# A change to a kernel

A Trainium2 kernel in raw Bass. Each change is traced through the code before it is run; then its result is given, and at the end why.

## The inputs

From the reference program:

~~~python
D_MODEL = 1024
BATCH = 1
SEQ = 256
DEPTH = 2
N_HEADS = 16
HEAD_DIM = D_MODEL // N_HEADS
ROPE_DIM = HEAD_DIM // 4
ROPE_THETA = 500000.0
NSA_KV_HEADS = 4
NSA_GROUP = N_HEADS // NSA_KV_HEADS
CMP_BLOCK = 32
CMP_STRIDE = 16
CMP_HIDDEN = 256
SEL_BLOCK = 64
SEL_TOPK = 16
WINDOW = 512
NSA_Q_CHUNK = 128
NSA_Q_DIM = N_HEADS * HEAD_DIM
NSA_KV_DIM = NSA_KV_HEADS * HEAD_DIM
NSA_IN = NSA_Q_DIM + 6 * NSA_KV_DIM + 3 * N_HEADS
MOBA_BLOCK = 256
MOBA_TOPK = 3
MOBA_Q_CHUNK = 64
D_FF = -(-8 * D_MODEL // (3 * 256)) * 256
ALPHA = (2 * DEPTH) ** 0.25
BETA = (8 * DEPTH) ** -0.25
N_NSA = (DEPTH + 1) // 2
N_MOBA = DEPTH // 2
LN_EPS = 1e-5
LARGE = 1e30
kernel_name = 'hybrid_nsa_moba_deepnorm'
~~~

The reference program's inputs, by name, type and shape:

~~~text
x: float32 [1, 256, 1024]
positions: int32 [1, 256]
nsa_w_in: float32 [1, 1024, 2608]
nsa_w_o: float32 [1, 1024, 1024]
nsa_ck_pos: float32 [1, 32, 64]
nsa_ck_w1: float32 [1, 2048, 256]
nsa_ck_w2: float32 [1, 256, 64]
nsa_cv_pos: float32 [1, 32, 64]
nsa_cv_w1: float32 [1, 2048, 256]
nsa_cv_w2: float32 [1, 256, 64]
moba_w_in: float32 [1, 1024, 3072]
moba_w_o: float32 [1, 1024, 1024]
ffn_wg: float32 [2, 1024, 2816]
ffn_wu: float32 [2, 1024, 2816]
ffn_wd: float32 [2, 2816, 1024]
ln1_g: float32 [2, 1024]
ln1_b: float32 [2, 1024]
ln2_g: float32 [2, 1024]
ln2_b: float32 [2, 1024]
~~~

## The kernel

This version passes the check below. Parts that the changes do not touch are left out, as marked.

~~~python
import math
from contextlib import ExitStack
import numpy as np
import concourse.bass as bass
from concourse import mybir
S = 256
D = 1024
HD = 64
NH = 16
KV = 4
HALF = 2
P = 128
KT = D // P
FF = 2816
FC = 256
NFC = FF // FC
CB = 32
CS = 16
NCMP = (S - CB) // CS + 1
HID = 256
ROPE = HD // 4
THETA = 500000.0
ALPHA = (2 * 2) ** 0.25
EPS = 1e-5
SCALE = HD ** -0.5
NEG = -1e30
UNIT = 2048
RAW = 3
SLOTS = 4
NSA_CHUNKS = 5
MOBA_CHUNKS = 6
U_NSA = 0
U_WO0 = U_NSA + 2 * NSA_CHUNKS
U_FF0 = U_WO0 + 4
U_MOBA = U_FF0 + 3 * NFC
U_WO1 = U_MOBA + 2 * MOBA_CHUNKS
U_FF1 = U_WO1 + 4
UNITS = U_FF1 + 3 * NFC
NSA_JOBS = 16
MOBA_JOBS = 8
JOBS = NSA_JOBS + MOBA_JOBS
def build(nc, x_rows, x_cols, stream, w_gates, w1, w2, cpos, positions, norms, out):
# ... lines 43 to 46 left out
    ALU = mybir.AluOpType
    ACT = mybir.ActivationFunctionType
    AX = mybir.AxisListType
    with ExitStack() as ctx:
        def sb(name, shape, dt=f32):
            return ctx.enter_context(nc.sbuf_tensor(name, shape, dt))
        def sem(name):
            return ctx.enter_context(nc.semaphore(name))
# ... lines 55 to 59 left out
        a_lo = sb("a_lo", [P, HALF, KT, P], f32r)
        kk = sb("kk", [P, 8, S])
        qT = sb("qT", [P, 8, S])
        rows = sb("rows", [P, 2, HALF, 512])
        twice = sb("twice", [P, HALF, 8, 2, HD])
        arena = sb("arena", [P, 8192])
        values = arena[:, 0:2048].rearrange("p (h n) -> p h n", h=HALF)
        probs = arena[:, 3072:4608].rearrange("p (b n) -> p b n", b=2)
        probsT = arena[:, 4608:6144].rearrange("p (b n) -> p b n", b=2)
        silu = arena[:, 6144:6656].rearrange("p (h n) -> p h n", h=HALF)
        h_rows = arena[:, 6656:7168].rearrange("p (h n) -> p h n", h=HALF)
        hid_rep = arena[:, 6656:7168].rearrange("p (m b n) -> p m b n", m=2, b=2)
        e_cmp = arena[:, 7168:7680].rearrange("p (h n c) -> p h n c", h=HALF, c=16)
        e_cmpT = arena[:, 7680:8192].rearrange("p (b h r) -> p b h r", b=2, h=HALF)
        s_cmpT = arena[:, 7680:8192].rearrange("p (b h r) -> p b h r", b=2, h=HALF)
        w1_sb = arena[:, :].rearrange("p (a j n) -> p a j n", a=2, n=HID)
        gain = rows[:, :, :, :].rearrange("p b h n -> p b (h n)")
        h_hi = sb("h_hi", [P, HALF, 2, P], f32r)
        h_lo = sb("h_lo", [P, HALF, 2, P], f32r)
        last_hi = sb("last_hi", [P, HALF, 2, P], f32r)
        last_lo = sb("last_lo", [P, HALF, 2, P], f32r)
        blocks_mem = sb("blocks_mem", [P, 2 * CS * KV * NCMP])
        blocks = blocks_mem[:, :].rearrange("p (t j g n) -> p t j g n", t=2, j=CS, g=KV)
        hid_rows = sb("hid_rows", [P, HID])
        hidT = sb("hidT", [P, 2, 2, KV, 16])
        w2k_sb = sb("w2k_sb", [P, 2, 2, HD])
        w2v_sb = sb("w2v_sb", [P, 2, HD])
        wg_raw = sb("wg_raw", [P, KT, 48])
        wg_hi = sb("wg_hi", [P, KT, 48], f32r)
        wg_lo = sb("wg_lo", [P, KT, 48], f32r)
        cpos_sb = sb("cpos_sb", [P, 2, CS])
        kcz = sb("kcz", [P, KV, 2, 16])
        vcz = blocks_mem[:, 0:1024].rearrange("p (b n d) -> p b n d", b=2, d=HD)
        cmp_stat = sb("cmp_stat", [P, 4, HALF * NH])
        gates = sb("gates", [P, HALF, NH, 3])
        neg_max = sb("neg_max", [P, JOBS, HALF, 2])
        sums = sb("sums", [P, JOBS, HALF, 2])
        coef = sb("coef", [P, JOBS, HALF, 2])
        pos_i = sb("pos_i", [P, HALF], i32)
        pos_f = sb("pos_f", [P, HALF])
        inv = sb("inv", [P, 16])
        phase = sb("phase", [P, 2, 16])
        ang = sb("ang", [P, 3, HALF, 16])
        cos2 = sb("cos2", [P, HALF, 16])
        sin2 = sb("sin2", [P, HALF, 16])
        turn = sb("turn", [P, 2, HALF, 8, 16])
        ident = sb("ident", [P, P])
        ident_b = sb("ident_b", [P, P], bf16)
        causal = sb("causal", [P, 2, P], bf16)
        cmp_mask = sb("cmp_mask", [P, HALF, 16])
        row_ok = sb("row_ok", [P, HALF])
        own_head = sb("own_head", [P, 8])
        bn = sb("bn", [P, 2, 6])
        mean_var = sb("mean_var", [P, 4, HALF, 2])
        var_eps = sb("var_eps", [P, 4, HALF])
        rstd = sb("rstd", [P, 4, HALF])
        minus_half = sb("minus_half", [P, 1])
        warm_in = sb("warm_in", [P, 256], bf16)
        ps = ctx.enter_context(nc.psum_tensor("ps", [P, 8, 512], f32))
        raw_in = [sem(f"raw_in{s}") for s in range(RAW)]
        hi_ready = sem("hi_ready")
        lo_ready = sem("lo_ready")
        w_used = sem("w_used")
        xT_in = [sem(f"xT_in{q}") for q in range(4)]
        piece_in = [sem(f"piece_in{n}") for n in range(3)]
        piece_hi = sem("piece_hi")
        piece_lo = sem("piece_lo")
        warm_in_ready = sem("warm_in_ready")
        warm = sem("warm")
        x_in = sem("x_in")
        small_in = sem("small_in")
        w1_in = sem("w1_in")
        gain_in = sem("gain_in")
        consts = sem("consts")
        a_hi_ready = sem("a_hi_ready")
        a_lo_ready = sem("a_lo_ready")
        wg_hi_ready = sem("wg_hi_ready")
        wg_lo_ready = sem("wg_lo_ready")
        evac = sem("evac")
        roped = sem("roped")
        twice_ready = sem("twice_ready")
        turned = sem("turned")
        set_a = sem("set_a")
        set_v = sem("set_v")
        angles_ready = sem("angles_ready")
        sincos_ready = sem("sincos_ready")
        hid_done = sem("hid_done")
        hid_rows_ready = sem("hid_rows_ready")
        hidT_done = sem("hidT_done")
        hid_ready = sem("hid_ready")
        rep_ready = sem("rep_ready")
        kv_cmp_done = sem("kv_cmp_done")
        kv_cmp_ready = sem("kv_cmp_ready")
        gates_done = sem("gates_done")
        gates_ready = sem("gates_ready")
        gatesT_done = sem("gatesT_done")
        gatesT_ready = sem("gatesT_ready")
        s_cmpT_done = sem("s_cmpT_done")
        s_cmpT_ready = sem("s_cmpT_ready")
        s_cmp_done = sem("s_cmp_done")
        s_cmp_ready = sem("s_cmp_ready")
        e_cmp_ready = sem("e_cmp_ready")
        e_cmp_scaled = sem("e_cmp_scaled")
# ... lines 163 to 189 left out
        SMALL = 6
        A_X, A_O0, A_N0, A_N1, A_O1 = 4, 12, 16, 20, 28
        KC, VC, Q0, Q1, KS, KW, MQ0, MQ1, MK0, MK1 = range(10)
        X_QUARTERS = ((0, 0), (1, 0), (0, 1), (1, 1))
        def nsa_job(i):
            t, branch = i // 2, i % 2
            s = branch * KV + t // 2
            return t, s, (64 * s, 64 * s), branch == 0, branch == 1
        def moba_job(i):
            return i, i, (128 * i, 128 * i + 64), True, True
        NSA = dict(jobs=NSA_JOBS, job=nsa_job, j0=0, a0=A_X, u=U_WO0)
        MOBA = dict(jobs=MOBA_JOBS, job=moba_job, j0=NSA_JOBS, a0=A_N1, u=U_WO1)
        MOBA_BANKS = [0, 2, 0, 2, 6, 6]
        CHUNK_BANKS = ((3, 1), (0, 3))
        AT_ONCE = 4
        TURN_UNITS = 3 * AT_ONCE
        SUM_BANK = [(2, 3, 0, 1), (4, 5, 6, 7)] * 2
        TURN_BANK = [(4, 5, 6, 7), (0, 1, 4, 5)] * 2
        PIECES = (((0, 1), (1, 2), (2, 4)), ((0, 2), (2, 4)))
        WARM_UP = 25
        def open_piece(u, n):
            return 2 * u + n
        def last_piece(u, n):
            return n == len(PIECES[u]) - 1
        acc_flat = ps[:, :, :].rearrange("p b n -> p (b n)")
        x_cols_raw = twice[:, :, :, :, :].rearrange("p h g t d -> p h (g t d)")
        def x_quarter(of, q):
            half, part = X_QUARTERS[q]
            return of[:, half, 512 * part:512 * (part + 1)]
# ... lines 219 to 221 left out
        hT_ps = ps[:, 2, :].rearrange("p (h t r) -> p h t r", h=HALF, t=2)
        def s_bank(b, h):
            return 2 * (1 - b) + h
        def out_ps(t):
            return ps[:, 6 + t % 2, 0:S].rearrange("p (h r) -> p h r", h=HALF)
        win_ps = ps[:, 2:4, :].rearrange("p b (t r) -> p (b t) r", r=S)
        def set_target(k, lo, hi):
            if k in (Q0, Q1, MQ0, MQ1):
                i = k % 2 if k >= MQ0 else k - Q0
                return qT[lo:hi, 4 * i:4 * i + 4, :]
            i = (k - KS) if k < MQ0 else k - MK0
            return kk[lo:hi, 4 * i:4 * i + 4, :]
        @block.sync
        def _(sp):
            def load_x(q):
                sp.dma_start(x_quarter(x_cols_raw, q), x_quarter(x_cols, q)).then_inc(xT_in[q], 16)
            def load_piece(u, n):
                k0, k1 = PIECES[u][n]
                at = slice(512 * k0, 512 * k1)
                landed = raw_in[u] if last_piece(u, n) else piece_in[open_piece(u, n)]
                sp.dma_start(raw[:, u, at], stream[u, :, at]).then_inc(landed, 16)
            load_x(0)
            load_x(1)
            load_piece(0, 2)
            load_x(2)
            load_piece(1, 0)
            load_x(3)
            load_piece(1, 1)
            sp.dma_start(raw[:, 2, :], stream[2]).then_inc(raw_in[2], 16)
            sp.dma_start(pos_i[:, :], positions).then_inc(small_in, 16)
            sp.dma_start(wg_raw[:, :, :], w_gates).then_inc(small_in, 16)
            sp.dma_start(cpos_sb[:, :, :], cpos).then_inc(small_in, 16)
            sp.dma_start(w2k_sb[:, :, 0, :], w2[:, 0, :, :]).then_inc(small_in, 16)
            sp.dma_start(w2k_sb[:, :, 1, :], w2[:, 0, :, :]).then_inc(small_in, 16)
            sp.dma_start(w2v_sb[:, :, :], w2[:, 1, :, :]).then_inc(small_in, 16)
            with sp.Fori(1, UNITS // RAW) as t:
                for s in range(RAW):
                    sp.wait_ge(lo_ready, (t - 1) * RAW + s + 1)
                    unit = stream[bass.ds(t * RAW + s, 1), :, :].rearrange("a p n -> (a p) n")
                    sp.dma_start(raw[:, s, :], unit).then_inc(raw_in[s], 16)
            for part in range(4):
                sp.wait_ge(x_ready, 12 + part + 1)
                half, at = part // 2, slice(512 * (part % 2), 512 * (part % 2 + 1))
                sp.dma_start(out[half, :, at], x[:, half, at]).then_inc(stored, 16)
            sp.wait_ge(stored, 16 * 4)
        @block.gpsimd
        def _(gp):
            steps = [0]
            def link(ins):
                steps[0] += 1
                ins.then_inc(g_step, 1)
                gp.wait_ge(g_step, steps[0])
            nc.gpsimd.memset(minus_half[:, :], -0.5).then_inc(warm, 1)
            freqs = np.power(np.float32(THETA), -np.arange(0, ROPE, 2, dtype=np.float32) / np.float32(ROPE))
            for j in range(ROPE // 2):
                nc.gpsimd.memset(inv[:, j:j + 1], float(freqs[j]))
                nc.gpsimd.memset(inv[:, 8 + j:9 + j], float(freqs[j]))
            nc.gpsimd.memset(phase[:, :, 0:8], 0.0)
            nc.gpsimd.memset(phase[:, 0, 8:16], 0.25)
            nc.gpsimd.memset(phase[:, 1, 8:16], math.pi / 2)
            nc.gpsimd.memset(row_ok[:, :], 1.0)
            nc.gpsimd.memset(own_head[:, :], 1.0)
            nc.gpsimd.memset(causal[:, :, :], 0.0)
            nc.gpsimd.memset(cmp_mask[:, :, :], 0.0)
            nc.gpsimd.memset(hidT[:, :, :, :, :], 0.0)
            nc.gpsimd.memset(kcz[:, :, :, :], 0.0)
            nc.gpsimd.memset(hid_rows[:, :], 0.0)
            nc.gpsimd.memset(ident_b[:, :], 0.0)
            link(nc.gpsimd.memset(ident[:, :], 0.0))
            for m in (ident, ident_b):
                nc.gpsimd.affine_select(out=m[:, :], in_=m[:, :], compare_op=ALU.not_equal, fill=1.0, base=0,
                                        pattern=[[-1, P]], channel_multiplier=1)
            nc.gpsimd.affine_select(out=causal[:, :, :], in_=causal[:, :, :], compare_op=ALU.is_ge, fill=NEG,
                                    base=0, pattern=[[0, 2], [-1, P]], channel_multiplier=1)
            nc.gpsimd.affine_select(out=cmp_mask[:, :, :], in_=cmp_mask[:, :, :], compare_op=ALU.is_ge, fill=NEG,
                                    base=1 - CB, pattern=[[P, HALF], [-CS, 16]], channel_multiplier=1)
            nc.gpsimd.affine_select(out=row_ok[:, :], in_=row_ok[:, :], compare_op=ALU.is_ge, fill=0.0,
                                    base=1 - CB, pattern=[[P, HALF]], channel_multiplier=1)
            link(nc.gpsimd.affine_select(out=own_head[:, :], in_=own_head[:, :], compare_op=ALU.is_ge, fill=0.0,
                                         base=0, pattern=[[-16, 8]], channel_multiplier=1))
            nc.gpsimd.affine_select(out=own_head[:, :], in_=own_head[:, :], compare_op=ALU.is_ge, fill=0.0,
                                    base=15, pattern=[[16, 8]], channel_multiplier=-1).then_inc(consts, 1)
            def load_gain(l):
                gp.dma_start(gain[:, 0, :], norms[l, 0:1, :].to_broadcast([P, D])).then_inc(gain_in, 16)
                gp.dma_start(gain[:, 1, :], norms[l, 1:2, :].to_broadcast([P, D])).then_inc(gain_in, 16)
            def roots(l):
                for half in range(HALF):
                    gp.wait_ge(var_ready, 2 * l + half + 1)
                    nc.gpsimd.tensor_tensor(rstd[:, l, half:half + 1], var_eps[:, l, half:half + 1],
                                            minus_half[:, :], ALU.pow).then_inc(rstd_ready, 1)
            def rows_done(sets, doubled):
                gp.wait_ge(turned, sets)
                gp.wait_ge(twice_ready, doubled)
            rows_done(Q1 + 1, 2)
            load_gain(0)
            roots(0)
            gp.wait_ge(x_ready, 4)
            load_gain(1)
            roots(1)
            rows_done(MK1 + 1, 2)
            load_gain(2)
            roots(2)
            gp.wait_ge(x_ready, 12)
            load_gain(3)
            roots(3)
        @block.scalar
        def _(act):
            units = [0]
            def copy(dst, src, scale=1.0):
                return nc.scalar.activation(dst, src, ACT.Copy, scale=scale)
            def round_unit(u, later=0):
                act.wait_ge(raw_in[u % RAW], 16 * TURN_UNITS // RAW * later + 16 * (u // RAW + 1))
                if u >= SLOTS:
                    act.wait_ge(w_used, TURN_UNITS * later + (u - SLOTS + 1))
                copy(w_hi[:, u % SLOTS, :], raw[:, u % RAW, :]).then_inc(hi_ready, 1)
            def round_to(end):
                for u in range(units[0], end):
                    round_unit(u)
                units[0] = max(units[0], end)
            def write_twice(b, lo, hi):
                for t in range(2):
                    last = copy(twice[:, :, lo:hi, t, :],
                                rows[:, b, :, HD * lo:HD * hi].rearrange("p h (g d) -> p h g d", d=HD))
                return last
            def copy_set(k):
                act.wait_ge(turned, k + 1)
                copy(set_target(k, 0, HD), (win_ps if k == KW else set_ps)[0:HD]).then_inc(set_a, 1)
            for n in range(2):
                at = slice(512 * n, 512 * (n + 1))
                act.dma_start(raw[:, 0, at], stream[0, :, at]).then_inc(piece_in[n], 16)
            act.wait_ge(warm, 1)
            copy(cmp_stat[:, 3, 0:1], minus_half[:, :])
            def x_hi(q):
                act.wait_ge(xT_in[q], 16)
                copy(x_quarter(a_hi_flat, q), x_quarter(x_cols_raw, q)).then_inc(a_hi_ready, 1)
            def part_hi(u, n):
                k0, k1 = PIECES[u][n]
                at = slice(512 * k0, 512 * k1)
                if last_piece(u, n):
                    act.wait_ge(raw_in[u], 16)
                else:
                    act.wait_ge(piece_in[open_piece(u, n)], 16)
                copy(w_hi[:, u, at], raw[:, u, at]).then_inc(hi_ready if last_piece(u, n) else piece_hi, 1)
# ... lines 365 to 377 left out
            def load_w1(piece):
                at = slice(CS // 2 * (piece % 2), CS // 2 * (piece % 2 + 1))
                act.dma_start(w1_sb[:, piece // 2, at], w1[:, piece // 2, at]).then_inc(w1_in, 16)
            load_w1(0)
# ... lines 382 to 411 left out
            for kv in range(2):
                at = slice(HD * kv, HD * kv + KV * NCMP)
                last = nc.scalar.activation(hid_rows[at, :], ps[at, 6, 0:HID], ACT.Gelu_apprx_tanh)
            last.then_inc(hid_rows_ready, 1)
# ... lines 416 to 433 left out
            def attend(jobs, job, j0, a0, u, evacuate_values):
                def exp(i):
# ... lines 436 to 439 left out
                    for half in range(HALF):
                        keys = P * (half + 1)
                        for h in range(2):
                            at = 2 * P * half + h * keys
                            last = nc.scalar.activation(probs[:, b, at:at + keys],
                                                        ps[:, s_bank(b, h), P * half:P * half + keys], ACT.Exp,
                                                        bias=neg_max[:, j0 + i, half, h:h + 1],
                                                        accum_out=sums[:, j0 + i, half, h:h + 1])
                    last.then_inc(p_ready, 1)
                def outputs_hi(i):
                    act.wait_ge(pv_done, j0 + i + 1)
                    t = job(i)[0]
                    copy(a_hi[:, :, t, :], out_ps(t)).then_inc(a_hi_ready, 1)
# ... lines 453 to 470 left out
            def norm_hi(l, u):
                round_to(u + 2 if l % 2 == 0 else u + 3)
                for half in range(HALF):
                    for part in range(2):
                        act.wait_ge(xT_done, 4 * l + 2 * half + part + 1)
                        copy(a_hi[:, half, 4 * part:4 * part + 4, :],
                             ps[:, TURN_BANK[l][2 * half + part], :].rearrange("p (k r) -> p k r", k=4)
                             ).then_inc(a_hi_ready, 1)
                    if half == 0:
                        round_to(u + 4)
            def ffn(u0, c0):
                def silu_of(c, whole):
                    act.wait_ge(w_used, whole)
                    nc.scalar.activation(silu[:, :, :], ps[:, 0:2, 0:FC], ACT.Silu).then_inc(silu_ready, 1)
                def silu_half(half, bank):
                    return nc.scalar.activation(silu[:, half, :], ps[:, bank, 0:FC], ACT.Silu)
                def hidden_hi(c, hi=h_hi):
                    act.wait_ge(hT_done, c0 + c + 1)
                    copy(hi[:, :, :, :], hT_ps).then_inc(h_hi_ready, 1)
# ... lines 490 to 516 left out
            def nsa_values():
                act.wait_ge(w_used, U_WO0)
                copy(values[:, :, 0:512], ps[:, 6:8, :]).then_inc(evac, 1)
            def moba_values(n):
                act.wait_ge(w_used, U_MOBA + 2 * (4 + n) + 2)
                copy(values[:, :, 512 * n:512 * (n + 1)], ps[:, 6:8, :]).then_inc(evac, 1)
# ... lines 523 to 545 left out
        def _(dve):
            steps = [0]
            units = [0]
            def link(ins):
                steps[0] += 1
                ins.then_inc(v_step, 1)
                dve.wait_ge(v_step, steps[0])
            def step(ins):
                steps[0] += 1
                ins.then_inc(v_step, 1)
                return steps[0]
            def minus(dst, a, b):
                return nc.vector.tensor_tensor(dst, a, b, ALU.subtract)
            def rest_of_unit(u, later=0):
                dve.wait_ge(hi_ready, TURN_UNITS * later + (u + 1))
                minus(w_lo[:, u % SLOTS, :], raw[:, u % RAW, :], w_hi[:, u % SLOTS, :].bitcast(f32)).then_inc(lo_ready, 1)
            def rest_to(end):
                for u in range(units[0], end):
                    rest_of_unit(u)
                units[0] = max(units[0], end)
            def rotate(b, chunks, count, heads):
                dve.wait_ge(evac, chunks)
                r = rows[:, b, :, 0:heads * HD].rearrange("p h (n d) -> p h n d", d=HD)
                t, u = turn[:, 0, :, 0:heads, :], turn[:, 1, :, 0:heads, :]
                def wide(table, lo, hi):
                    return table[:, :, lo:hi].unsqueeze(2).to_broadcast([P, HALF, heads, hi - lo])
                nc.vector.tensor_tensor(t, r[:, :, :, 0:16], wide(cos2, 0, 16), ALU.mult)
                nc.vector.tensor_tensor(u[:, :, :, 0:8], r[:, :, :, 8:16], wide(sin2, 0, 8), ALU.mult)
                link(nc.vector.tensor_tensor(u[:, :, :, 8:16], r[:, :, :, 0:8], wide(sin2, 8, 16), ALU.mult))
                nc.vector.tensor_tensor(r[:, :, :, 0:16], t, u, ALU.add).then_inc(roped, 1)
                dve.wait_ge(roped, count)
            def copy_set(k):
                dve.wait_ge(turned, k + 1)
                nc.vector.tensor_copy(set_target(k, HD, P), (win_ps if k == KW else set_ps)[HD:P]).then_inc(set_v, 1)
            def x_lo(q):
                dve.wait_ge(a_hi_ready, q + 1)
                minus(x_quarter(a_lo_flat, q), x_quarter(x_cols_raw, q),
                      x_quarter(a_hi_flat, q).bitcast(f32)).then_inc(a_lo_ready, 1)
            def part_lo(u, n):
                k0, k1 = PIECES[u][n]
                at = slice(512 * k0, 512 * k1)
                if last_piece(u, n):
                    dve.wait_ge(hi_ready, u + 1)
                else:
                    dve.wait_ge(piece_hi, open_piece(u, n) + 1)
                minus(w_lo[:, u, at], raw[:, u, at],
                      w_hi[:, u, at].bitcast(f32)).then_inc(lo_ready if last_piece(u, n) else piece_lo, 1)
            nc.vector.memset(warm_in[:, :], 1.0).then_inc(warm_in_ready, 1)
            x_lo(0)
            part_lo(0, 0)
# ... lines 596 to 605 left out
            dve.wait_ge(consts, 1)
            link(nc.vector.tensor_copy(pos_f[:, :], pos_i[:, :]))
            link(nc.vector.tensor_tensor(ang[:, 0], pos_f[:, :].unsqueeze(2).to_broadcast([P, HALF, 16]),
                                         inv[:, :].unsqueeze(1).to_broadcast([P, HALF, 16]), ALU.mult))
            link(nc.vector.scalar_tensor_tensor(ang[:, 1], ang[:, 0], 1.0 / (2 * math.pi),
                                                phase[:, 0:1, :].to_broadcast([P, HALF, 16]), ALU.mult, ALU.add))
            ROUND = 1.5 * 2.0 ** 23
            link(nc.vector.tensor_scalar(ang[:, 1], ang[:, 1], ROUND, None, ALU.add))
            link(nc.vector.tensor_scalar(ang[:, 1], ang[:, 1], ROUND, None, ALU.subtract))
            C1 = 6.28125
            C2 = float(np.floor((2 * math.pi - C1) * 2 ** 20) / 2 ** 20)
            C3 = 2 * math.pi - C1 - C2
            for part in (C1, C2, C3):
                link(nc.vector.scalar_tensor_tensor(ang[:, 0], ang[:, 1], -part, ang[:, 0], ALU.mult, ALU.add))
            link(nc.vector.tensor_tensor(ang[:, 0], ang[:, 0], phase[:, 1:2, :].to_broadcast([P, HALF, 16]), ALU.add))
            LIMIT = 3.1415925
            nc.vector.tensor_scalar(ang[:, 1], ang[:, 0], LIMIT, -LIMIT, ALU.min, ALU.max).then_inc(angles_ready, 1)
# ... lines 623 to 628 left out
            nc.vector.tensor_scalar(sin2[:, :, 0:8], ang[:, 2, :, 0:8], -1.0, None, ALU.mult)
            link(nc.vector.tensor_copy(sin2[:, :, 8:16], ang[:, 2, :, 0:8]))
            rotate(0, 1, 1, KV)
            rest_to(5)
            for kv, k in ((0, KC), (1, VC)):
                dve.wait_ge(turned, k + 1)
                for part in range(2):
                    lo = HD * part
                    src = ps[lo:lo + HD, 4 + 2 * kv:6 + 2 * kv, :].rearrange("p b (g n j) -> p j (b g) n", n=16, j=CS)
                    last = nc.vector.tensor_tensor(
                        blocks[lo:lo + HD, kv, :, :, :], src[:, :, :, part:part + NCMP],
# ... lines 640 to 668 left out
            dve.wait_ge(s_cmp_done, 1)
            link(nc.vector.tensor_tensor(
                e_cmp[:, :, :, :], ps[:, 1, :].rearrange("p (h n c) -> p h n c", h=HALF, c=16),
                cmp_mask[:, :, :].unsqueeze(2).to_broadcast([P, HALF, NH, 16]), ALU.add))
            rotate(1, 4, 4, 8)
            link(nc.vector.tensor_reduce(cmp_stat[:, 0, :].rearrange("p (h n) -> p h n", h=HALF), e_cmp, AX.X, ALU.max))
            minus(e_cmp, e_cmp, cmp_stat[:, 0, :].rearrange("p (h n) -> p h n", h=HALF).unsqueeze(3)
                  .to_broadcast([P, HALF, NH, 16])).then_inc(s_cmp_ready, 1)
            dve.wait_ge(e_cmp_ready, 1)
            link(nc.vector.tensor_reduce(cmp_stat[:, 1, :].rearrange("p (h n) -> p h n", h=HALF), e_cmp, AX.X, ALU.add))
            link(nc.vector.reciprocal(cmp_stat[:, 2, :], cmp_stat[:, 1, :]))
            dve.wait_ge(gates_ready, 1)
            by_head = cmp_stat[:, 2:4, :].rearrange("p s (h n) -> p s h n", h=HALF)
            link(nc.vector.tensor_tensor(by_head[:, 1], by_head[:, 0], gates[:, :, :, 0], ALU.mult))
            link(nc.vector.tensor_tensor(by_head[:, 0], by_head[:, 1],
                                         row_ok[:, :].unsqueeze(2).to_broadcast([P, HALF, NH]), ALU.mult))
            nc.vector.tensor_tensor(e_cmp[:, :, :, :], e_cmp[:, :, :, :], by_head[:, 0].unsqueeze(3).to_broadcast([P, HALF, NH, 16]),
# ... lines 686 to 688 left out
            def attend(jobs, job, j0, a0, u):
                def row_maxima(i):
                    b = i % 2
                    dve.wait_ge(s_ready, j0 + i + 1)
                    for half in range(HALF):
                        keys = P * (half + 1)
                        last = nc.vector.tensor_reduce(
                            neg_max[:, j0 + i, half, :],
                            ps[:, s_bank(b, 0):s_bank(b, 1) + 1, P * half:P * half + keys], AX.X, ALU.max, negate=True)
                    last.then_inc(max_ready, 1)
                def scale_probs(i):
                    dve.wait_ge(p_ready, j0 + i + 1)
                    link(nc.vector.reciprocal(coef[:, j0 + i, :, :], sums[:, j0 + i, :, :]))
                    for half in range(HALF):
                        keys = P * (half + 1)
                        for h in range(2):
                            at = slice(2 * P * half + h * keys, 2 * P * half + (h + 1) * keys)
                            one_over_sum = coef[:, j0 + i, half, h:h + 1]
                            if j0 == 0:
# ... lines 708 to 714 left out
                def outputs_lo(i):
                    t = job(i)[0]
                    dve.wait_ge(a_hi_ready, a0 + t + 1)
                    minus(a_lo[:, :, t, :], out_ps(t), a_hi[:, :, t, :].bitcast(f32)).then_inc(a_lo_ready, 1)
# ... lines 719 to 738 left out
            def norm(l, u, a0):
                def quarter_sums(half, part):
                    if half == 1 and (part == 1 or l % 2 == 0):
                        dve.wait_ge(w_used, u - 1 + part)
                    else:
                        dve.wait_ge(sums_done, 5 * (l // 2) + 2 * (l % 2) + 2 * half + part + 1)
                def add_residual(half, part):
                    at = slice(512 * part, 512 * (part + 1))
                    quarter_sums(half, part)
                    return step(nc.vector.scalar_tensor_tensor(x[:, half, at], x[:, half, at], ALPHA,
                                                               ps[:, SUM_BANK[l][2 * half + part], :], ALU.mult, ALU.add))
                def quarter_statistics(half, part):
                    dve.wait_ge(v_step, add_residual(half, part))
                    return step(nc.vector.bn_stats(bn[:, part, :], x[:, half, 512 * part:512 * (part + 1)]))
                def last_quarter_statistics(half):
                    dve.wait_ge(v_step, quarter_statistics(half, 1))
                    aggregated = step(nc.vector.bn_aggr(mean_var[:, l, half, :], bn[:, :, :].rearrange("p a b -> p (a b)")))
                    dve.wait_ge(v_step, aggregated)
                    nc.vector.tensor_scalar(var_eps[:, l, half:half + 1], mean_var[:, l, half, 1:2],
                                            EPS, None, ALU.add).then_inc(var_ready, 1)
                def finish(half):
                    for part in range(2):
                        at = slice(512 * part, 512 * (part + 1))
                        last = step(nc.vector.scalar_tensor_tensor(x[:, half, at], x[:, half, at], mean_var[:, l, half, 0:1],
                                                                   gain[:, 0, at], ALU.subtract, ALU.mult))
                    dve.wait_ge(rstd_ready, 2 * l + half + 1)
                    dve.wait_ge(v_step, last)
                    for part in range(2):
                        at = slice(512 * part, 512 * (part + 1))
                        nc.vector.scalar_tensor_tensor(x[:, half, at], x[:, half, at], rstd[:, l, half:half + 1],
                                                       gain[:, 1, at], ALU.mult, ALU.add).then_inc(x_ready, 1)
                def columns_lo(half, part):
                    dve.wait_ge(a_hi_ready, a0 + 2 * half + part + 1)
                    minus(a_lo[:, half, 4 * part:4 * part + 4, :],
                          ps[:, TURN_BANK[l][2 * half + part], :].rearrange("p (k r) -> p k r", k=4),
                          a_hi[:, half, 4 * part:4 * part + 4, :].bitcast(f32)).then_inc(a_lo_ready, 1)
# ... lines 775 to 794 left out
                def hidden(c):
                    dve.wait_ge(silu_ready, c0 + c + 1)
                    nc.vector.tensor_tensor(h_rows[:, :, :], silu[:, :, :], ps[:, 0:2, FC:2 * FC],
                                            ALU.mult).then_inc(h_ready, 1)
                def hidden_lo(c, hi=h_hi, lo=h_lo):
                    dve.wait_ge(h_hi_ready, c0 + c + 1)
                    minus(lo[:, :, :, :], hT_ps, hi[:, :, :, :].bitcast(f32)).then_inc(h_lo_ready, 1)
                def hidden_half(half, bank):
                    return nc.vector.tensor_tensor(h_rows[:, half, :], silu[:, half, :], ps[:, bank, FC:2 * FC], ALU.mult)
# ... lines 804 to 847 left out
            norm(3, UNITS, None)
        @block.tensor
        def _(pe):
            def product(dst, hi, lo, m_hi, m_lo, start, stop):
                nc.tensor.matmul(dst, hi, m_hi, start=start, stop=False)
                nc.tensor.matmul(dst, hi, m_lo, start=False, stop=False)
                return nc.tensor.matmul(dst, lo, m_hi, start=False, stop=stop)
            def rows_by_weights(u, unit, half, bank, tiles=range(4)):
                s = u % SLOTS
                for k in tiles:
                    at = slice(512 * k, 512 * (k + 1))
                    kt = 4 * unit + k
                    last = product(ps[:, bank, :], a_hi[:, half, kt, :], a_lo[:, half, kt, :],
                                   w_hi[:, s, at], w_lo[:, s, at], start=kt == 0, stop=kt == KT - 1)
                return last
            def one_unit(u, unit, banks, halves=(0, 1), count=None):
                pe.wait_ge(lo_ready, (u if count is None else count) + unit + 1)
                for half in halves:
                    last = rows_by_weights(u + unit, unit, half, banks[half])
                if 1 in halves:
                    last.then_inc(w_used, 1)
            def chunk(u, banks, count=None):
                for unit in range(2):
                    one_unit(u, unit, banks, count=count)
            def turn_x(l, half):
                for part in range(2):
                    pe.wait_ge(x_ready, 4 * l + 2 * half + part + 1)
                    for k in range(4 * part, 4 * part + 4):
                        at = 512 * TURN_BANK[l][2 * half] + P * k
                        last = nc.tensor.transpose(acc_flat[:, at:at + P], x[:, half, P * k:P * (k + 1)], ident[:, :])
                    last.then_inc(xT_done, 1)
            def first_chunk(u, ready, l, banks, next_bank):
# ... lines 880 to 894 left out
            def set_free(k):
                if k > Q0:
                    pe.wait_ge(set_a, k - 2)
                pe.wait_ge(set_v, k)
            def turn_rows(k, b):
                for t in range(4):
                    for half in range(HALF):
                        last = nc.tensor.transpose(set_ps[:, t, P * half:P * (half + 1)],
                                                   rows[:, b, half, P * t:P * (t + 1)], ident[:, :])
                last.then_inc(turned, 1)
            def turn_twice(g0, dst):
                for g in range(KV):
                    for half in range(HALF):
                        last = nc.tensor.transpose(dst[:, g, P * half:P * (half + 1)],
                                                   twice[:, half, g0 + g, :, :].rearrange("p t d -> p (t d)"), ident[:, :])
                last.then_inc(turned, 1)
            pe.wait_ge(warm_in_ready, 1)
            for _ in range(WARM_UP):
                nc.tensor.matmul(ps[:, 7, 0:256], warm_in[:, 0:P], warm_in[:, :], start=True, stop=True)
            for u in range(2):
                for n, (k0, k1) in enumerate(PIECES[u]):
# ... lines 916 to 941 left out
            for half in range(HALF):
                last = nc.tensor.transpose(ps[:, 7, 48 * half:48 * (half + 1)], hid_rows[0:48, P * half:P * (half + 1)],
                                           ident[0:48, 0:48])
            last.then_inc(gates_done, 1)
            one_unit(4, 1, (0, 1))
            pe.wait_ge(w1_in, 16 * 4)
            for j in range(CS):
                for kv in range(2):
                    last = nc.tensor.matmul(ps[HD * kv:HD * kv + KV * NCMP, 6, 0:HID],
                                            blocks[:, kv, j, :, :].rearrange("p g n -> p (g n)"), w1_sb[:, kv, j, :],
                                            start=j == 0, stop=j == CS - 1)
# ... lines 953 to 959 left out
            for m in range(2):
                last = nc.tensor.transpose(ps[:, 6, HID + P * m:HID + P * (m + 1)],
                                           hid_rows[:, P * m:P * (m + 1)], ident[:, :])
            last.then_inc(hidT_done, 1)
            one_unit(6, 0, (2, 3), halves=(1,))
            pe.wait_ge(rep_ready, 1)
            pe.wait_ge(evac, 3)
            for m in range(2):
                nc.tensor.matmul(ps[:, 1, 0:64], w2k_sb[:, m, :, :].rearrange("p t d -> p (t d)"),
                                 hidT[:, m, 0, :, :].rearrange("p g n -> p (g n)"), start=m == 0, stop=m == 1)
            for hb in range(2):
                for m in range(2):
                    last = nc.tensor.matmul(ps[:, 1, 64 * (hb + 1):64 * (hb + 2)], hid_rep[:, m, hb, :], w2v_sb[:, m, :],
                                            start=m == 0, stop=m == 1)
            last.then_inc(kv_cmp_done, 1)
            one_unit(6, 1, (2, 3), halves=(0,))
            pe.wait_ge(set_a, 2)
            pe.wait_ge(set_v, Q1 + 1)
            pe.wait_ge(kv_cmp_ready, 1)
            for t in range(8):
                on, at = 32 * (t % 4), S * (t // 4)
                last = nc.tensor.matmul(ps[on:on + 32, 0, at:at + S], kcz[:, t // 2, :, :].rearrange("p t n -> p (t n)"),
                                        qT[:, t, :], start=True, stop=True)
            last.then_inc(s_cmpT_done, 1)
            one_unit(6, 1, (2, 3), halves=(1,))
            pe.wait_ge(s_cmpT_ready, 1)
            for half in range(HALF):
                for b in range(2):
                    at = 256 * half + P * b
                    last = nc.tensor.transpose(ps[:, 1, at:at + P], s_cmpT[:, b, half, :], ident[:, :])
            last.then_inc(s_cmp_done, 1)
            pe.wait_ge(gates_ready, 1)
            one_unit(8, 0, (6, 7))
            pe.wait_ge(twice_ready, 2)
            turn_twice(0, set_ps)
            pe.wait_ge(evac, 4)
            turn_twice(4, win_ps)
            def scores(job, j0, i):
                q, k = job(i)[:2]
                b = i % 2
                if j0 + i >= 2:
                    pe.wait_ge(p_ready, j0 + i - 1)
                for half in range(HALF):
                    keys = P * (half + 1)
                    for h in range(2):
                        on = slice(HD * h, HD * (h + 1))
                        nc.tensor.matmul(ps[:, s_bank(b, h), P * half:P * half + keys], qT[on, q, P * half:P * (half + 1)],
                                         kk[on, k, 0:keys], start=half == 0, stop=False)
                for h in range(2):
                    diagonal = ps[:, s_bank(b, h), :].rearrange("p (c k) -> p c k", k=S)[:, :, 0:P]
                    last = nc.tensor.matmul(diagonal, ident_b[:, :], causal[:, :, :], start=False, stop=True)
                last.then_inc(s_ready, 1)
            def turn_probs(i_all):
                b = i_all % 2
                pe.wait_ge(p_scaled, i_all + 1)
                if i_all > 0:
                    pe.wait_ge(pT_ready_a, i_all)
                    pe.wait_ge(pT_ready_v, i_all)
                for h in range(2):
                    for half in range(HALF):
                        at = 256 * half + h * P * (half + 1)
                        nc.tensor.transpose(acc_flat[:, 2048 + P * (2 * h + half):2048 + P * (2 * h + half + 1)],
                                            probs[:, b, at:at + P], ident[:, :])
                for h in range(2):
                    at = 256 + h * S + P
                    last = nc.tensor.transpose(acc_flat[:, 2560 + P * h:2560 + P * (h + 1)], probs[:, b, at:at + P], ident[:, :])
                last.then_inc(pT_done, 1)
            def weigh_values(job, j0, i, a0):
                t, _, cols, first, last_one = job(i)
                b = i % 2
                pe.wait_ge(pT_ready_a, j0 + i + 1)
                pe.wait_ge(pT_ready_v, j0 + i + 1)
                if t >= 2 and first:
                    pe.wait_ge(a_lo_ready, a0 + t - 1)
                dst = ps[:, 6 + t % 2, 0:S]
                if j0 == 0 and first:
                    nc.tensor.matmul(dst, vcz[:, t // 4, 2 * (t % 4):2 * (t % 4) + 2, :].rearrange("p n d -> p (n d)"),
                                     e_cmpT[:, t // 4, :, :].rearrange("p h r -> p (h r)"), start=True, stop=False)
                for h in range(2):
                    nc.tensor.matmul(dst[HD * h:HD * (h + 1)], values[:, 0, cols[h]:cols[h] + HD],
                                     probsT[:, b, S * h:S * (h + 1)], start=j0 > 0, stop=False)
                for h in range(2):
                    last = nc.tensor.matmul(dst[HD * h:HD * (h + 1), P:S], values[:, 1, cols[h]:cols[h] + HD],
                                            probsT[:, b, 512 + P * h:512 + P * (h + 1)], start=False, stop=last_one)
                last.then_inc(pv_done, 1)
            def attend(jobs, job, j0, a0, u):
                for i in range(jobs):
                    if i + 2 < jobs:
                        scores(job, j0, i + 2)
                    else:
                        c = i - (jobs - 2)
                        if c == 0:
                            pe.wait_ge(a_lo_ready, a0 + 4)
                            pe.wait_ge(p_ready, j0 + jobs - 1)
                        pe.wait_ge(lo_ready, u + c + 1)
                        rows_by_weights(u + c, 0, 0, SUM_BANK[0][c])
# ... lines 1056 to 1063 left out
            def output_weights(u, a0, l):
                for unit in range(2, 4):
                    pe.wait_ge(lo_ready, u + unit + 1)
                    pe.wait_ge(a_lo_ready, a0 + 7)
                    rows_by_weights(u + unit, 1, 0, SUM_BANK[l][unit - 2], tiles=range(3))
                    pe.wait_ge(a_lo_ready, a0 + 8)
                    rows_by_weights(u + unit, 1, 0, SUM_BANK[l][unit - 2], tiles=range(3, 4)).then_inc(sums_done, 1)
                for unit in range(4):
                    if unit == 2:
                        turn_x(l, 0)
                    rows_by_weights(u + unit, unit // 2, 1, SUM_BANK[l][2 + unit % 2]).then_inc(w_used, 1)
            def ffn(u0, c0, ready, l):
                def down_part(s, half, k, hi, lo, start, stop, c):
                    at = slice(1024 * k + 512 * c, 1024 * k + 512 * (c + 1))
                    return product(ps[:, 4 + 2 * half + c, :], hi[:, half, k, :], lo[:, half, k, :],
                                   w_hi[:, s, at], w_lo[:, s, at], start=start, stop=stop)
                def down(s, start):
                    for half in range(HALF):
                        for k in range(2):
                            for c in range(2):
                                last = down_part(s, half, k, h_hi, h_lo, start and k == 0, False, c)
                    last.then_inc(w_used, 1)
                def turn_hidden(c):
                    pe.wait_ge(h_ready, c0 + c + 1)
                    for half in range(HALF):
                        for t in range(2):
                            last = nc.tensor.transpose(hT_ps[:, half, t, :], h_rows[:, half, P * t:P * (t + 1)], ident[:, :])
                    last.then_inc(hT_done, 1)
                def step(c, at, later):
                    chunk(at - 1, (0, 1), count=later + (at - 1))
                    pe.wait_ge(h_lo_ready, c0 + c)
                    pe.wait_ge(lo_ready, later + (at + 2))
                    down((at + 1) % SLOTS, False)
                    turn_hidden(c)
                first_chunk(u0, ready, l, CHUNK_BANKS[0], CHUNK_BANKS[1][0])
# ... lines 1099 to 1106 left out
                pe.wait_ge(lo_ready, u0 + 5)
                down((u0 + 4) % SLOTS, True)
                turn_hidden(1)
                with pe.Fori(0, (NFC - 3) // AT_ONCE) as t:
# ... lines 1111 to 1117 left out
                for cols in range(2):
                    down_part(s_before, 0, 0, h_hi, h_lo, False, False, cols)
                turn_hidden(c)
                for cols in range(2):
                    down_part(s_before, 0, 1, h_hi, h_lo, False, False, cols)
                pe.wait_ge(h_lo_ready, c0 + NFC)
                pe.wait_ge(lo_ready, u0 + 3 * NFC)
                for cols in range(2):
                    for k in range(2):
                        last = down_part(s_last, 0, k, last_hi, last_lo, False, k == 1, cols)
                    last.then_inc(sums_done, 1)
                for k in range(2):
                    for cols in range(2):
                        last = down_part(s_before, 1, k, h_hi, h_lo, False, False, cols)
                last.then_inc(w_used, 1)
                for cols in range(2):
                    if cols == 1 and l + 1 < 3:
                        turn_x(l + 1, 0)
                    for k in range(2):
                        last = down_part(s_last, 1, k, last_hi, last_lo, False, k == 1, cols)
                    last.then_inc(sums_done if cols == 0 else w_used, 1)
            one_unit(8, 1, (6, 7), halves=(0,))
            pe.wait_ge(e_cmp_scaled, 1)
            for hb in range(2):
                for half in range(HALF):
                    at = P * (2 * hb + half)
                    last = nc.tensor.transpose(ps[:, 1, at:at + P],
                                               e_cmp[:, half, 8 * hb:8 * hb + 8, :].rearrange("p n c -> p (n c)"), ident[:, :])
            last.then_inc(e_cmpT_done, 1)
            pe.wait_ge(set_a, KW - 1)
# ... lines 1148 to 1177 left out
def _unit(block):
    return block.reshape(-1, P, block.shape[-1]).transpose(1, 0, 2).reshape(P, -1)
def _columns(w, lo, hi):
    return [_unit(w[512 * i:512 * (i + 1), lo:hi]) for i in range(2)]
def _output(w):
    cols = [_columns(w, 512 * c, 512 * (c + 1)) for c in range(2)]
    return [cols[c][tiles] for tiles in range(2) for c in range(2)]
def _network(wg, wu, wd):
    units = []
    for c in range(NFC):
        at = slice(FC * c, FC * (c + 1))
        units += _columns(np.concatenate([wg[:, at], wu[:, at]], axis=1), 0, 2 * FC)
        if c > 0:
            units.append(_unit(wd[FC * (c - 1):FC * c]))
    units.append(_unit(wd[FC * (NFC - 1):]))
    return units
def kernel(x, positions, nsa_w_in, nsa_w_o, nsa_ck_pos, nsa_ck_w1, nsa_ck_w2, nsa_cv_pos, nsa_cv_w1, nsa_cv_w2,
# ... lines 1195 to 1198 left out
    w_in, w_moba = a["nsa_w_in"][0], a["moba_w_in"][0]
    kv = NH * HD
    part = [w_in[:, kv + 256 * i:kv + 256 * (i + 1)] for i in range(6)]
    chunks = [np.concatenate([part[0], part[1]], axis=1), w_in[:, 0:512], w_in[:, 512:1024],
# ... lines 1203 to 1210 left out
    def halves(w):
        return w.reshape(2, CS, HD, -1).transpose(0, 2, 1, 3).reshape(P, CS, -1)
    rows = a["x"][0].reshape(HALF, P, D)
    arrays = {
        "x_rows": rows.transpose(1, 0, 2),
        "x_cols": rows.reshape(HALF, P, KT, P).transpose(3, 0, 2, 1).reshape(P, HALF, KT * P),
        "stream": np.stack(units),
        "w_gates": w_in[:, kv + 6 * KV * HD:].reshape(KT, P, 3 * NH).transpose(1, 0, 2),
        "w1": np.stack([halves(a["nsa_ck_w1"][0]), halves(a["nsa_cv_w1"][0])], axis=1),
        "w2": np.stack([a[n][0].reshape(2, P, HD).transpose(1, 0, 2) for n in ("nsa_ck_w2", "nsa_cv_w2")], axis=1),
        "cpos": np.stack([a[n][0].reshape(2, CS, HD).transpose(0, 2, 1).reshape(P, CS)
                          for n in ("nsa_ck_pos", "nsa_cv_pos")], axis=1),
        "positions": a["positions"][0].reshape(HALF, P).transpose(1, 0),
        "norms": np.stack([np.stack([a[f"ln{i}_{p}"][l] for p in "gb"]) for l in range(2) for i in (1, 2)]),
    }
    nc = bacc.Bacc("TRN2", target_bir_lowering=False, num_devices=1)
    ins = {}
    for name, value in arrays.items():
        arrays[name] = np.ascontiguousarray(value)
        ins[name] = nc.dram_tensor(name, arrays[name].shape, mybir.dt.from_np(arrays[name].dtype),
                                   kind="ExternalInput").ap()
    out = nc.dram_tensor("out", [HALF, P, D], mybir.dt.float32, kind="ExternalOutput").ap()
# ... lines 1233 to 1237 left out
~~~

## The check

Each version is built for the chip and then run in the instruction-level simulator with its race detector on. The run must end, and the outputs must be finite and agree with the reference within bounds. A version can fail by a data race, a semaphore race, a deadlock, NaN or inf, wrong values, a read of memory that it has not written, or a refusal by the build. The simulator fills memory that was never written with NaN and refuses most reads of bytes that still belong to an earlier tile.

## Change 1, to the kernel above

~~~diff
--- before.py
+++ after.py
@@ -104,8 +104,8 @@
         sin2 = sb("sin2", [P, HALF, 16])
         turn = sb("turn", [P, 2, HALF, 8, 16])
         ident = sb("ident", [P, P])
-        ident_b = sb("ident_b", [P, P], bf16)
-        causal = sb("causal", [P, 2, P], bf16)
+        ident_b = sb("ident_b", [P, 2, P], bf16)
+        causal = sb("causal", [P, 2, 2, P], bf16)
         cmp_mask = sb("cmp_mask", [P, HALF, 16])
         row_ok = sb("row_ok", [P, HALF])
         own_head = sb("own_head", [P, 8])
@@ -114,7 +114,7 @@
         var_eps = sb("var_eps", [P, 4, HALF])
         rstd = sb("rstd", [P, 4, HALF])
         minus_half = sb("minus_half", [P, 1])
-        warm_in = sb("warm_in", [P, 256], bf16)
+        warm_in = kk[:, 0, 0:P].bitcast(bf16)
         ps = ctx.enter_context(nc.psum_tensor("ps", [P, 8, 512], f32))
         raw_in = [sem(f"raw_in{s}") for s in range(RAW)]
         hi_ready = sem("hi_ready")
@@ -281,18 +281,23 @@
             nc.gpsimd.memset(phase[:, 1, 8:16], math.pi / 2)
             nc.gpsimd.memset(row_ok[:, :], 1.0)
             nc.gpsimd.memset(own_head[:, :], 1.0)
-            nc.gpsimd.memset(causal[:, :, :], 0.0)
+            nc.gpsimd.memset(causal[:, :, :, :], 0.0)
             nc.gpsimd.memset(cmp_mask[:, :, :], 0.0)
             nc.gpsimd.memset(hidT[:, :, :, :, :], 0.0)
             nc.gpsimd.memset(kcz[:, :, :, :], 0.0)
             nc.gpsimd.memset(hid_rows[:, :], 0.0)
-            nc.gpsimd.memset(ident_b[:, :], 0.0)
+            nc.gpsimd.memset(ident_b[:, :, :], 0.0)
             link(nc.gpsimd.memset(ident[:, :], 0.0))
-            for m in (ident, ident_b):
-                nc.gpsimd.affine_select(out=m[:, :], in_=m[:, :], compare_op=ALU.not_equal, fill=1.0, base=0,
-                                        pattern=[[-1, P]], channel_multiplier=1)
-            nc.gpsimd.affine_select(out=causal[:, :, :], in_=causal[:, :, :], compare_op=ALU.is_ge, fill=NEG,
-                                    base=0, pattern=[[0, 2], [-1, P]], channel_multiplier=1)
+            link(nc.gpsimd.affine_select(out=ident[:, :], in_=ident[:, :], compare_op=ALU.not_equal, fill=1.0, base=0,
+                                         pattern=[[-1, P]], channel_multiplier=1))
+            for h in range(2):
+                on = slice(HD * h, HD * (h + 1))
+                link(nc.gpsimd.affine_select(out=ident_b[on, :, :], in_=ident_b[on, :, :], compare_op=ALU.not_equal, fill=1.0,
+                                             base=0, pattern=[[HD, 2], [-1, P]], channel_multiplier=1))
+            for h in range(2):
+                on = slice(HD * h, HD * (h + 1))
+                link(nc.gpsimd.affine_select(out=causal[on, :, :, :], in_=causal[on, :, :, :], compare_op=ALU.is_ge, fill=NEG,
+                                             base=0, pattern=[[HD, 2], [0, 2], [-1, P]], channel_multiplier=1))
             nc.gpsimd.affine_select(out=cmp_mask[:, :, :], in_=cmp_mask[:, :, :], compare_op=ALU.is_ge, fill=NEG,
                                     base=1 - CB, pattern=[[P, HALF], [-CS, 16]], channel_multiplier=1)
             nc.gpsimd.affine_select(out=row_ok[:, :], in_=row_ok[:, :], compare_op=ALU.is_ge, fill=0.0,
@@ -1005,9 +1010,11 @@
                         on = slice(HD * h, HD * (h + 1))
                         nc.tensor.matmul(ps[:, s_bank(b, h), P * half:P * half + keys], qT[on, q, P * half:P * (half + 1)],
                                          kk[on, k, 0:keys], start=half == 0, stop=False)
-                for h in range(2):
-                    diagonal = ps[:, s_bank(b, h), :].rearrange("p (c k) -> p c k", k=S)[:, :, 0:P]
-                    last = nc.tensor.matmul(diagonal, ident_b[:, :], causal[:, :, :], start=False, stop=True)
+                for n in range(2):
+                    for h in range(2):
+                        on = slice(HD * h, HD * (h + 1))
+                        diagonal = ps[:, s_bank(b, h), :].rearrange("p (c k) -> p c k", k=S)[:, :, 0:P]
+                        last = nc.tensor.matmul(diagonal, ident_b[on, n, :], causal[on, n, :, :], start=False, stop=n == 1)
                 last.then_inc(s_ready, 1)
             def turn_probs(i_all):
                 b = i_all % 2
~~~

### Trace

1. The hunks, in order.
 - Hunk 1: `ident_b` goes from `[P, P]` to `[P, 2, P]` bf16, and `causal` from `[P, 2, P]` to `[P, 2, 2, P]` bf16.
 - Hunk 2: `warm_in` stops being a tensor and becomes `kk[:, 0, 0:P].bitcast(bf16)`, a view of SBUF that belongs to `kk`.
 - Hunk 3: the GpSimd memsets take the new ranks. The loop over `(ident, ident_b)` becomes one linked select on `ident`, two on halves of `ident_b` and two on halves of `causal`. This touches semaphore `g_step`.
 - Hunk 4: in the PE's `scores`, two full-height mask matmuls become four of 64 rows each, into banks `s_bank(b, 0)` and `s_bank(b, 1)`. `s_ready` is still incremented on the last.

2. Space. Per partition, `ident_b` goes from 256 to 512 bytes, `causal` from 512 to 1024, and `warm_in` loses 512. The net growth is 256 bytes.
 The printed tensors add up as follows:
 - `a_lo`, `kk`, `qT`, `rows`, `twice`: 5 x 8192 = 40960; `arena` 32768; the four `h_*`/`last_*` tensors 8192; `blocks_mem` 7680.
 - `hid_rows`, `hidT`, `w2k_sb`: 3072; `w2v_sb` 512; the three `wg_*` 4608; `cpos_sb` 128; `kcz`, `cmp_stat` 1024; `gates` 384; `neg_max`, `sums`, `coef` 1152.
 - `turn` 2048; `ident` 512; the remaining tables and statistics (`pos_*`, `inv`, `phase`, `ang`, `cos2`, `sin2`, `cmp_mask`, `row_ok`, `own_head`, `bn`, `mean_var`, `var_eps`, `rstd`, `minus_half`) 1180.
 - Old `ident_b`, `causal`, `warm_in`: 1280.
 The sum is 105500 before the change. Lines 55 to 59 are left out. The used names `raw` (3 x 2048 x 4 = 24576), `w_hi` and `w_lo` (4 x 2048 x 4 = 32768 each), `x` and `a_hi` (8192 each) would add 106496, giving 211996 before and 212252 after. The Trainium skill's SBUF page puts usable space at about 208 KiB, which is 212992. About 740 bytes would remain, enough for modest padding of the small tensors. The hidden sizes are inferred, so a small doubt stays.

3. The view `warm_in`. `kk` is `[P, 8, S]` fp32, so `kk[:, 0, 0:P]` is 128 words, or 512 bytes, which reads as 256 bf16 elements. The users are `nc.vector.memset(warm_in[:, :], 1.0)`, `warm_in[:, 0:P]` and `warm_in[:, :]`, and the matmul output `ps[:, 7, 0:256]` has 256 columns. The shapes match if `bitcast` scales the last dimension. The printed uses of `bitcast` only go between f32r and f32, so the scaling is not shown, but it is the plain meaning of the call.

4. Do the warm-up bytes clash with the real `kk`? The first printed writer of `kk` is `copy_set(KS)`: `set_target` gives `kk[lo:hi, 0:4, :]`. Both copies follow `wait_ge(turned, k + 1)`, which is 5 for KS = 4. `turned` is incremented by PE transposes that come after the 25 warm-up matmuls in PE program order. The Trainium skill's TensorE page says matmuls complete in program order, and a transpose is one of them. So at `turned >= 5` all warm-up reads are over. The memset itself comes before `warm_in_ready`, which the PE awaits before the first warm-up, so memset, read and overwrite form one chain for ScalarE and VectorE alike.

5. Is a fp32 reader of `kk` exposed to the bf16 ones? The printed reader is `kk[on, k, 0:keys]` in `scores`. The two copies together write partitions 0 to 63 and 64 to 127 of the whole set, covering slot 0 columns 0 to 255. The visible tail has `pe.wait_ge(set_a, KW - 1)`, with more waits beyond in lines that are left out and unchanged. No old bytes survive there.

6. The GpSimd chain. `link(memset(ident))` used to stand before every select and still does. GpSimd's queue is strict FIFO per Q7 core, and each select reads and writes its own partitions, so each core rereads only bytes it wrote itself. The five new links raise `steps` from 1 to 6 before `cmp_mask`. `link` on `own_head` then waits for 7. Each wait names its own count, and the whole GpSimd block is printed with no absolute use of `g_step`. `consts` still comes at the end, later than before but after every mask select has been awaited.

7. Contents of `ident_b`. For half h, row p' in 0..63, block n, column j, the affine value is p' + 64n - j, with 1 filled where it is 0. Row p' = 0: n = 0 has its 1 at j = 0, n = 1 at j = 64. Row 63: j = 63 and j = 127. This assumes that the channel counts from the operand's first partition.
 For h = 1, if the channel were absolute, row 64 would give 64 + 64n - j: n = 0 lands at j = 64, and n = 1 at j = 128, which does not exist. The odd head would then lose its mask in rows 0 to 63, giving finite wrong values. Which holds? The Trainium skill does not say for this instruction. The old selects all started at partition 0, so they do not settle it. An instruction carries a start address and a count of active channels, and VectorE state is described as counted from the start partition, which favours the relative reading. This remains the main uncertainty.

8. Contents of `causal` under the relative reading: value p' + 64n - j >= 0 keeps 0, otherwise NEG. Summing `ident_b[on, n, :].T @ causal[on, n]` over n puts causal row 64n + p' at output row 64n + p'. Output row 0 gets NEG for j >= 1; row 64 (n = 1, p' = 0) for j >= 65; row 127 never. The other block adds zeros, as 0 times a finite NEG is zero. This equals the old product exactly. Pattern `[[HD, 2], [0, 2], [-1, P]]` matches the `[64, 2, 2, 128]` operand, with three free dimensions within a four-dimension form.

9. The mask matmuls. Stationary `ident_b[on, n, :]` is 64 x 128, moving `causal[on, n, :, :]` is 64 x (2 x 128), and the output is 128 x 2 x 128: 256 columns in one bank. Do two row tiles meet in one bank? h = 0 uses rows 0 to 63 and bank `s_bank(b, 0)`, h = 1 rows 64 to 127 and `s_bank(b, 1)`; for b = 0 these are banks 2 and 3, for b = 1 banks 0 and 1. The score matmuls use the same row halves for the same banks. So each bank sees one row tile within a job, and the row-tile collision the PSUM page warns of does not arise here.

10. Accumulation. Per bank, `start=half == 0` clears the bits and writes columns 0:128, then half 1 writes 128:384. The diagonal names 0:128 and 256:384, both already set, so both mask matmuls add. `stop` moves to n = 1, the last matmul of each bank. `s_ready` rides on n = 1, h = 1, and PE completion order covers the h = 0 bank. Jobs 0 and 8 use banks 2 and 3, job 15 banks 0 and 1; the `p_ready` wait is untouched.

11. Other readers of the old names: no printed line indexes `ident_b` or `causal` in the old rank. Part of the PE block is left out (lines 916 to 941 and others) and cannot be checked.

12. Weighing. No order or value fault follows from the printed lines. The riskiest new access is `warm_in` inside `kk`, closed by `wait_ge(turned, k + 1)` in both `copy_set` functions. What remains is channel numbering at partition 64 (wrong values if absolute) and the tight SBUF total. The forecast is a pass.

Verdict before the run: it passes the check (chance of passing: 83 in 100).

### Result

The version passed the check. It also gave the right result on a Trainium2 chip.

## Why change 1 passed

A near version failed with a data race:

~~~text
PsumBankConflict: PSUM bank conflict (core 0): PE WRITE(ps) and the earlier PE WRITE(ps) both use PSUM bank 2, partitions 0-31, and nothing orders them: the earlier instruction is PE instruction #388 and engine PE is only synchronized with PE instructions through #367. PSUM collision: two Tensor Engine matmuls from different row tiles (stationary operands at SBUF partitions 0 and 64, tiling mode 64x128) write the same PSUM bank quadrant (partitions 0-127 and 0-127) without ordering. The PE array runs different row tiles of one tiling mode concurrently; on trn2 this is NRT error 1004 (PSUM_COLLISION) at 4 or more fp32 columns per matmul and silently wrong sums at 1-2 columns.
[cut]
~~~

From that version to this one (the hunks that bear on the fault; one other is left out):

~~~diff
--- before.py
+++ after.py
@@ -105,6 +105,6 @@
         turn = sb("turn", [P, 2, HALF, 8, 16])
         ident = sb("ident", [P, P])
-        ident_b = sb("ident_b", [P, P], bf16)
-        causal = sb("causal", [P, 2, P], bf16)
+        ident_b = sb("ident_b", [P, 2, P], bf16)
+        causal = sb("causal", [P, 2, 2, P], bf16)
         cmp_mask = sb("cmp_mask", [P, HALF, 16])
         row_ok = sb("row_ok", [P, HALF])
@@ -282,16 +282,21 @@
             nc.gpsimd.memset(row_ok[:, :], 1.0)
             nc.gpsimd.memset(own_head[:, :], 1.0)
-            nc.gpsimd.memset(causal[:, :, :], 0.0)
+            nc.gpsimd.memset(causal[:, :, :, :], 0.0)
             nc.gpsimd.memset(cmp_mask[:, :, :], 0.0)
             nc.gpsimd.memset(hidT[:, :, :, :, :], 0.0)
             nc.gpsimd.memset(kcz[:, :, :, :], 0.0)
             nc.gpsimd.memset(hid_rows[:, :], 0.0)
-            nc.gpsimd.memset(ident_b[:, :], 0.0)
+            nc.gpsimd.memset(ident_b[:, :, :], 0.0)
             link(nc.gpsimd.memset(ident[:, :], 0.0))
-            for m in (ident, ident_b):
-                nc.gpsimd.affine_select(out=m[:, :], in_=m[:, :], compare_op=ALU.not_equal, fill=1.0, base=0,
-                                        pattern=[[-1, P]], channel_multiplier=1)
-            nc.gpsimd.affine_select(out=causal[:, :, :], in_=causal[:, :, :], compare_op=ALU.is_ge, fill=NEG,
-                                    base=0, pattern=[[0, 2], [-1, P]], channel_multiplier=1)
+            link(nc.gpsimd.affine_select(out=ident[:, :], in_=ident[:, :], compare_op=ALU.not_equal, fill=1.0, base=0,
+                                         pattern=[[-1, P]], channel_multiplier=1))
+            for h in range(2):
+                on = slice(HD * h, HD * (h + 1))
+                link(nc.gpsimd.affine_select(out=ident_b[on, :, :], in_=ident_b[on, :, :], compare_op=ALU.not_equal, fill=1.0,
+                                             base=0, pattern=[[HD, 2], [-1, P]], channel_multiplier=1))
+            for h in range(2):
+                on = slice(HD * h, HD * (h + 1))
+                link(nc.gpsimd.affine_select(out=causal[on, :, :, :], in_=causal[on, :, :, :], compare_op=ALU.is_ge, fill=NEG,
+                                             base=0, pattern=[[HD, 2], [0, 2], [-1, P]], channel_multiplier=1))
             nc.gpsimd.affine_select(out=cmp_mask[:, :, :], in_=cmp_mask[:, :, :], compare_op=ALU.is_ge, fill=NEG,
                                     base=1 - CB, pattern=[[P, HALF], [-CS, 16]], channel_multiplier=1)
@@ -1006,9 +1011,9 @@
                         nc.tensor.matmul(ps[:, s_bank(b, h), P * half:P * half + keys], qT[on, q, P * half:P * (half + 1)],
                                          kk[on, k, 0:keys], start=half == 0, stop=False)
-                for turn_of in range(2):
+                for n in range(2):
                     for h in range(2):
-                        on = slice(HD * ((h + turn_of) % 2), HD * ((h + turn_of) % 2 + 1))
+                        on = slice(HD * h, HD * (h + 1))
                         diagonal = ps[:, s_bank(b, h), :].rearrange("p (c k) -> p c k", k=S)[:, :, 0:P]
-                        last = nc.tensor.matmul(diagonal, ident_b[on, :], causal[on, :, :], start=False, stop=turn_of == 1)
+                        last = nc.tensor.matmul(diagonal, ident_b[on, n, :], causal[on, n, :, :], start=False, stop=n == 1)
                 last.then_inc(s_ready, 1)
             def turn_probs(i_all):
~~~

The place most likely to break is the split mask product in `scores`. Each bank `s_bank(b, h)` already receives a score matmul from rows `slice(HD * h, HD * (h + 1))`. With nothing but queue order between them, the split mask must come from those same rows, and `on = slice(HD * h, HD * (h + 1))` keeps it so: head 0 uses rows 0 to 63, head 1 rows 64 to 127, in separate banks. The other 64 mask rows are reached through block n of `ident_b` and `causal`, stored in the same partitions.

The near version swapped halves with `(h + turn_of) % 2`. At `turn_of == 1` the bank of head 0 took rows 64 to 127 after rows 0 to 63. The message names bank 2 and stationary operands at partitions 0 and 64, in mode 64x128. The pair is likely two of these writes; the message names only #388.

The rule, from the message and the PSUM page: different row tiles of one tiling mode may not write one bank quadrant unordered, and TensorE queue order does not order them. The kernel before the change used full-height `ident_b[:, :]`, so its mask matmuls were not row tiles of the 64-row mode.

The trace in hindsight. Step 9 decided it, by comparing row halves with banks.

Step 6 is false in "each core rereads only bytes it wrote itself". Pool cores are counted from the operand's start, so a select on partitions 64 to 127 runs on cores 0 to 3, while the full memset there ran on cores 4 to 7. What orders it is the awaited `link(nc.gpsimd.memset(ident[:, :], 0.0))`, which step 6 quotes.

Step 2 is false in its table group "1180": it adds to 1196, so 105516, and with the inferred tensors 212012 and 212268, leaving roughly 500 bytes of about 212,800. Only the inferred tensors rested on left-out lines; the wrong group is printed.

The result settles the space doubt, the `bitcast` shape of step 3 and the channel numbering step 7 left open: the simulator and the chip both gave right values.

To carry over. When a full-height matmul is split into row halves, list for each PSUM bank which stationary start partitions write it, counting the matmuls already there; two different row tiles of one tiling mode in one bank quadrant need ordering beyond the TensorE queue. When a Pool operand starts at another partition than its producer's, look for an awaited semaphore between them.
